# A change to a kernel

A Trainium2 kernel in raw Bass. Each change is traced through the code before it is run; then its result is given, and at the end why.

## The inputs

From the reference program:

~~~python
D_MODEL = 1024
BATCH = 1
SEQ = 1024
DEPTH = 2
CHUNK = 64
N_A_LAYERS = DEPTH // 2
N_B_LAYERS = DEPTH - N_A_LAYERS
SSM_GROUP = 16
N_GROUPS = D_MODEL // SSM_GROUP
SSM_STATE = 64
DT_MIN = 1e-3
DT_MAX = 1e-1
N_HEADS = 8
HEAD_DIM = 64
V_DIM = 2 * HEAD_DIM
ROT_DIM = HEAD_DIM // 4
ROPE_THETA = 500000.0
Q_BLOCK = 128
LAMBDA_INIT_STD = 0.1
FFN_HIDDEN = ((8 * D_MODEL + 3 * 256 - 1) // (3 * 256)) * 256
EPS = 1e-6
kernel_name = "s5_then_shared_kv_diff_attention_trunk"
~~~

The reference program's inputs, by name, type and shape:

~~~text
x: float32 [1, 1024, 1024]
norm_mix_g: float32 [2, 1024]
norm_ffn_g: float32 [2, 1024]
ffn_w1: float32 [2, 1024, 2816]
ffn_w3: float32 [2, 1024, 2816]
ffn_w2: float32 [2, 2816, 1024]
ssm_lam_re: float32 [1, 64, 64]
ssm_lam_im: float32 [1, 64, 64]
ssm_log_dt: float32 [1, 64]
ssm_b_re: float32 [1, 64, 64, 16]
ssm_b_im: float32 [1, 64, 64, 16]
ssm_c_re: float32 [1, 64, 16, 64]
ssm_c_im: float32 [1, 64, 16, 64]
ssm_d: float32 [1, 1024]
ssm_w_glu: float32 [1, 1024, 2048]
kv_norm_g: float32 [1024]
w_kv: float32 [1024, 2048]
attn_w_q: float32 [1, 1024, 1024]
attn_lq1: float32 [1, 64]
attn_lk1: float32 [1, 64]
attn_lq2: float32 [1, 64]
attn_lk2: float32 [1, 64]
attn_subln_g: float32 [1, 128]
attn_w_o: float32 [1, 1024, 1024]
final_norm_g: float32 [1024]
~~~

## The kernel

This version passes the check below. Parts that the changes do not touch are left out, as marked.

~~~python
import math
from contextlib import ExitStack
import concourse.bass as bass
import numpy as np
from concourse import mybir
F32 = mybir.dt.float32
F32R = mybir.dt.float32r
ALU = mybir.AluOpType
ACT = mybir.ActivationFunctionType
AX = mybir.AxisListType
P = 128
L = 1024
# ... lines 13 to 15 left out
FP = F // 256
T = 8
NC = L // T
CH = 16
# ... lines 20 to 25 stand in the diff
VD = 128
EPS = 1e-6
SCALE = 64 ** -0.5
LAM_INIT = 0.8 - 0.6 * math.exp(-0.3)
# ... lines 30 to 33 left out
def trunk(nc, a, out):
    base = (nc.sbuf_base + 31) // 32 * 32
    def sb(name, shape, kb, dt=F32):
        return nc.alloc_sbuf_tensor_at(name, shape, dt, offset=base + int(kb * 1024))
    ident = sb("ident", [P, P], 0)
# ... lines 39 to 47 stand in the diff
    mx = sb("mx", [P, 16], 3.125)
    nb = sb("nb", [P, 16], 3.1875)
    es = sb("es", [P, 16], 3.25)
    er = sb("er", [P, 16], 3.3125)
# ... lines 52 to 75 left out
    e1 = [sb("e1_q0", [P, P], 1), sb("e1_q1", [P, 2 * P], 1.5)] \
        + [sb(f"e1_{n}", [P, L], kb) for n, kb in enumerate((132, 136, 140))] * 2
    e2 = [sb(f"e2_{n}", [P, L], kb) for n, kb in enumerate((144, 196))]
    dg = [sb(f"dg{n}", [P, P], 204 + 0.5 * n) for n in range(4)]
    pt_hi = sb("pt_hi", [P, KT, 256], 172, F32R)
    pt_lo = sb("pt_lo", [P, KT, 256], 180, F32R)
    otf = sb("otf", [P, L], 188)
    osq = sb("osq", [P, L], 192)
# ... lines 84 to 123 stand in the diff
        ps = ctx.enter_context(nc.psum_tensor("ps", [P, 8, 512], F32))
        sem = lambda name: ctx.enter_context(nc.semaphore(name))
        consts_in, params_in, h_in = sem("consts_in"), sem("params_in"), sem("h_in")
        bc_in = sem("bc_in")
        u_in = [sem(f"u_in{k}") for k in range(4)]
        sq_done, part_done, rms_pe, rms_ms, rms_rt, rms_rs = map(
            sem, "sq_done part_done rms_pe rms_ms rms_rt rms_rs".split())
        u_done, u_pool = sem("u_done"), sem("u_pool")
# ... lines 132 to 138 stand in the diff
        a_rdy, b_rdy, c_rdy = sem("a_split"), sem("b_split"), sem("c_split")
        tile, act_ev, dve_ev = sem("tile_done"), sem("act_evacuated"), sem("dve_evacuated")
        sig_done, h_add = sem("sig_done"), sem("h_added")
        hid_h, hid_l = sem("hid_hi_done"), sem("hid_lo_done")
        nsq, nacc, ncol, nms, nrt, nrs, nbc, nf, nhi, nlo = map(
            sem, "n_sq n_acc n_col n_ms n_rt n_rs n_bcast n_full n_hi n_lo".split())
        rot_in, rotp, rsum, rhi, rlo = map(sem, "rot_in rot_permuted rot_sum rot_hi rot_lo".split())
        stored, v_stored = [sem("stored_0"), sem("stored_1")], [sem("v_stored_a"), sem("v_stored_b")]
        lam_d, lam_e, lam_done = sem("lam_d"), sem("lam_e"), sem("lam_done")
        kq_in, v_in = [sem("kq_loaded_0"), sem("kq_loaded_1")], sem("v_loaded")
        vh_done, vl_done = sem("v_hi_done"), sem("v_lo_done")
        sc, masked, mxd, nbd, exd = map(sem, "scores masked max_done negmax exp_done".split())
        er_done, ec_done, p_done = map(sem, "er_done ec_done p_done".split())
        pt_tr, pth, ptl = map(sem, "pt_transposed pt_hi_done pt_lo_done".split())
        pv, oc, oq = sem("pv_done"), sem("o_copied"), sem("o_squared")
        ocol, oms, ort, ors, obc, onfd, onh, onl = map(
            sem, "o_col o_ms o_rt o_rs o_bcast o_full o_hi o_lo".split())
        out_done = [sem("out_done0"), sem("out_done1")]
        kinds = []
        for hf in range(2):
# ... lines 159 to 161 left out
        number = {key: n for n, key in enumerate(kinds)}
        def evacuated(n):
            mine = by_act[kinds[n][0]]
            return (s5_act if mine else s5_dve), sum(by_act[k[0]] == mine for k in kinds[:n + 1])
# ... lines 166 to 173 left out
        A_GLU, A_F0, A_KVQ, A_WO, A_F1 = 4, 12, 12 + FA, 32 + FA, 32 + FA
        D_GLU, D_F0, D_KVQ, D_WO, D_F1 = 4, 12, 12 + FD, 28 + FD, 36 + FD
        block = ctx.enter_context(nc.Block())
# ... lines 177 to 190 stand in the diff
                if not first:
                    sp.wait_ge(split, 2 * n)
                sp.dma_start(t[:, :, :], src).then_inc(loaded, 16)
# ... lines 194 to 199 stand in the diff
            sp.wait_ge(s5_full, len(kinds))
            load(raw_a, chunk("glu_a", 0), a_in, a_rdy, 0, True)
            sp.dma_start(h[:, :, :], a["x_t"]).then_inc(h_in, 16)
            with sp.Fori(1, 4) as i:
# ... lines 204 to 216 left out
            sp.wait_ge(tile, T_KVQ)
            sp.dma_start(cos_t[:, :], a["cos_t"]).then_inc(rot_in, 16)
            sp.dma_start(sin_t[:, :], a["sin_t"]).then_inc(rot_in, 16)
            def store_kq(g, n):
                sp.wait_ge(rlo, 8 * g + n + 1)
# ... lines 222 to 224 left out
            def store_v(c):
                sp.wait_ge(act_ev, A_KVQ + 8 + c + 1)
# ... lines 227 to 247 left out
            sp.wait_ge(stored[0], 32 * 7)
            sp.wait_ge(v_stored[0], 32)
            sp.wait_ge(v_stored[1], 32)
            sp.wait_ge(a_rdy, 2 * N_KVQ + 12)
            sp.wait_ge(b_rdy, 2 * N_KVQ + 12)
# ... lines 253 to 256 left out
            sp.wait_ge(stored[0], 256)
            sp.wait_ge(stored[1], 256)
            sp.wait_ge(tile, T_WO)
            load_kq(1, 1)
            with sp.Fori(0, 3) as j:
                for n in range(2):
                    sp.wait_ge(vl_done, j * 2 + (n + 1))
                    load_v(j * 2 + (n + 1))
                    sp.wait_ge(sc, j * 32 + (16 * n + 16))
                    load_kq(j * 2 + (n + 2), n)
            sp.wait_ge(vl_done, NH - 1)
            load_v(NH - 1)
            sp.wait_ge(sc, 16 * (NH - 1))
# ... lines 270 to 273 left out
            for k in range(KT):
                sp.wait_ge(nf, 24 + k + 1)
                sp.dma_start(out[:, k, :], tmp[k % 2][:, :]).then_inc(out_done[k % 2], 16)
            sp.wait_ge(out_done[0], 16 * KT // 2)
            sp.wait_ge(out_done[1], 16 * KT // 2)
        @block.gpsimd
        def _(pl):
            steps = [0]
            def step(ins):
                steps[0] += 1
                ins.then_inc(pool, 1)
                pl.wait_ge(pool, steps[0])
# ... lines 286 to 318 stand in the diff
                    pl.wait_ge(tile, used)
                view = (lambda t: t[:, x:x + 1, :]) if rows else (lambda t: t[:, :, 128 * x:128 * x + 128])
                one = ones[:, 0:1].unsqueeze(2).to_broadcast(view(raw).shape)
                pl.tensor_tensor(view(w[0]), view(raw), one, ALU.mult).then_inc(w_hi, 1)
                pl.wait_ge(w_hi, hi)
                pl.tensor_tensor(view(w[1]), view(raw), view(w[0]), ALU.subtract).then_inc(ready, 1)
# ... lines 325 to 331 left out
            def ffn(layer, n0, t0, free, hi0):
                ab(n0, free, hi0)
                def c_chunk(i, hi):
                    for x in range(2):
                        split(raw_c, wc, x, c_in, i + layer * FP, c_rdy, i * 12 + (t0 + 1), hi + x,
                              rows=True)
# ... lines 338 to 343 left out
            def kvq_split(n, free, hi, gain, sc):
                for k, (raw, w, loaded, ready) in enumerate(((raw_a, wa, a_in, a_rdy),
# ... lines 346 to 353 left out
                    for x in range(2):
# ... lines 355 to 358 left out
                        pl.tensor_tensor(w_l, v, w_h, ALU.subtract).then_inc(ready, 1)
# ... lines 360 to 372 left out
            def low_x(i):
                pl.wait_ge(onh, i + 1)
                x1, x2 = (x[:, bass.ds(i, 1), :].rearrange("p o c -> p (o c)") for x in (x_lo, x_hi))
                pl.tensor_tensor(x1, onf[:, :], x2, ALU.subtract).then_inc(onl, 1)
# ... lines 377 to 396 left out
        PT_USES = [(q, k0, min(4, q + 1 - k0)) for q in range(8) for k0 in range(0, q + 1, 4)]
        def pt_of(q):
            return [n for n, use in enumerate(PT_USES) if use[0] == q]
        def h_ready(m, k):
            return ((h_add, KT), (dve_ev, D_KVQ - 8 + k + 1), (dve_ev, D_WO + k + 1),
# ... lines 402 to 408 stand in the diff
                    pe.matmul(ps[:, 7, :], same_j[:, :], sq[k % 2][:, 4 * n:4 * n + 4, :],
                              start=(k == 0 and n == 0), stop=(k == 3 and n == 3))\
                        .then_inc(rms_pe if k == 3 and n == 3 else part_done, 1)
            def batch(n, kind, hf, k):
# ... lines 413 to 415 left out
                if n >= 8:
                    pe.wait_ge(*evacuated(n - 8))
                if kind == "wt":
# ... lines 419 to 425 stand in the diff
                        pe.wait_ge(u_done, 1)
                        pe.wait_ge(u_pool, 1)
                    pe.wait_ge(*evacuated(number["wt", hf, k]))
                    for n8 in range(8):
# ... lines 430 to 470 stand in the diff
                    for n4 in range(4):
                        j = 4 * (k % 2) + n4
                        ins = pe.transpose(ps[:, b, P * n4:P * n4 + P], z[:, k // 8, j, P * (k // 2 % 4):P * (k // 2 % 4) + P],
                                           ident[:, :])
                ins.then_inc(s5_full, 1)
            s5_batches(pe, [(kind, hf) for kind in ("wt", "v", "g", "y", "z") for hf in range(2)], batch)
# ... lines 477 to 484 left out
            def two_products(ws, wcols, rows):
                for k in range(KT):
                    pe.wait_ge(nlo, rows + k + 1)
# ... lines 488 to 614 left out
            def turn_p(i, q):
                pe.wait_ge(p_done, i * 8 + (q + 1))
                for n in pt_of(q):
                    _, k0, cnt = PT_USES[n]
# ... lines 619 to 640 left out
            def step(i, q, n, cur, prev):
                if cur:
                    scores(i, q, n)
                if q % 2 == 0 and (cur if q >= 4 else prev):
                    values(i, q // 2 - 2) if q >= 4 else values(i - 1, q // 2 + 2)
                if q == 3 and prev:
                    pe.wait_ge(ors, i)
                    spread(ps, 6, rs, obc)
                if cur if q >= 2 else prev:
                    turn_p(i, q - 2) if q >= 2 else turn_p(i - 1, q + 6)
                if q == 2 and prev:
                    pe.wait_ge(oq, i * 4)
                    for t in range(KT):
                        ins = pe.matmul(ps[:, 7, t:t + 1], osq[:, P * t:P * t + P], ones[:, :],
                                        start=True, stop=True)
                    ins.then_inc(ocol, 1)
# ... lines 657 to 685 left out
        def _(ac):
            steps = [0]
            def step(ins):
                steps[0] += 1
                ins.then_inc(act, 1)
                ac.wait_ge(act, steps[0])
            ac.wait_ge(params_in, 16)
            ac.activation(prm[:, 3, :], prm[:, 2, :], ACT.Exp).then_inc(prm_exp, 1)
            ac.wait_ge(prm_arg, 1)
            ac.activation(prm[:, 6, :], prm[:, 4, :], ACT.Exp).then_inc(prm_exp, 1)
            ac.wait_ge(lam_d, 1)
            ac.activation(lams[:, 0:2], lams[:, 0:2], ACT.Exp).then_inc(lam_e, 1)
            ac.wait_ge(prm_arg, 2)
            ac.activation(prm[:, 9, :], prm[:, 8, :], ACT.Sin).then_inc(prm_sin, 1)
            ac.activation(prm[:, 10, :], prm[:, 8, :], ACT.Sin, scale=0.5).then_inc(prm_sin, 1)
# ... lines 701 to 706 left out
            ac.wait_ge(rms_ms, 1)
            ac.activation(rfull[:, :], rfull[:, :], ACT.Sqrt).then_inc(rms_rt, 1)
            def batch(n, kind, hf, k):
# ... lines 710 to 721 stand in the diff
                                  ps[:, b, :].rearrange("p (q r c) -> p q r c", q=2, r=2), ACT.Copy)\
# ... lines 723 to 737 stand in the diff
                    o = x_hi[:, k // 2, :].rearrange("p (c j) -> p j c", j=T)
                    o = o[:, 4 * (k % 2):4 * (k % 2) + 4, :]
                    ins = ac.activation(o, ps[:, b, :].rearrange("p (j c) -> p j c", j=4), ACT.Copy)
                    ins.then_inc(act_ev, A_GLU) if k == 15 else ins.then_inc(z_hi, 1)
            ac.wait_ge(prm_done, 2)
            ac.activation(gt[:, :, :], ones[:, 0:1].unsqueeze(2).to_broadcast([P, 2 * HP, P]), ACT.Copy,
                          scale=0.0)
# ... lines 745 to 754 left out
            def norm(m):
# ... lines 756 to 763 left out
                if m < 3:
                    for k in range(KT):
                        ac.wait_ge(nf, KT * m + k + 1)
                        ac.activation(x_hi[:, k, :], tmp[k % 2][:, :], ACT.Copy).then_inc(nhi, 1)
            def ffn(layer, t0, d0):
# ... lines 769 to 771 left out
                def high(x, n):
                    ac.wait_ge(dve_ev, n)
                    ac.activation(hid[0][:, x, :], tmp[2][:, :], ACT.Copy).then_inc(hid_h, 1)
# ... lines 775 to 787 left out
            def rotated(g, a0, t0):
                def high(n):
# ... lines 790 to 793 left out
                    ac.activation(rk_hi[n % 2][:, :], rk[n % 2][:, :], ACT.Copy).then_inc(rhi, 1)
                for n in range(8):
                    ac.wait_ge(tile, t0 + n + 1)
                    ac.activation(wide(xk[n % 2][:, :]), two(n % 2), ACT.Copy).then_inc(act_ev, 1)
# ... lines 798 to 801 left out
            for c in range(4):
# ... lines 803 to 805 left out
                ac.activation(stg[c % 2][:, :, :].rearrange("p (b x) c -> p b (x c)", x=2),
                              ps[:, 4 * (c % 2):4 * (c % 2) + 4, :], ACT.Copy).then_inc(act_ev, 1)
# ... lines 808 to 816 left out
            def turned_p(i, q):
# ... lines 818 to 820 left out
                for n in pt_of(q):
                    _, k0, cnt = PT_USES[n]
                    c0 = P * (q % 2)
                    ac.wait_ge(pt_tr, i * 12 + (n + 1))
                    ac.activation(pt_hi[:, k0:k0 + cnt, c0:c0 + P],
                                  ps[:, 4 + n % 2, 0:P * cnt].rearrange("p (k c) -> p k c", c=P),
                                  ACT.Copy).then_inc(pth, 1)
            def outputs(i, b):
# ... lines 829 to 832 left out
                ac.activation(otf[:, 256 * b:256 * b + 256], o, ACT.Copy).then_inc(oc, 1)
                ac.activation(osq[:, 256 * b:256 * b + 256], o, ACT.Square).then_inc(oq, 1)
            def step(i, q, cur, prev):
                if q == 3 and prev:
                    ac.wait_ge(oms, i)
                    ac.activation(rt[:, :], ms[:, :], ACT.Sqrt).then_inc(ort, 1)
                if cur:
                    exps(i, q)
                if q % 2 == 0 and (cur if q >= 4 else prev):
                    outputs(i, q // 2 - 2) if q >= 4 else outputs(i - 1, q // 2 + 2)
                if cur if q >= 2 else prev:
                    turned_p(i, q - 2) if q >= 2 else turned_p(i - 1, q + 6)
                if q == 3 and prev:
                    ac.wait_ge(onfd, i)
                    ac.wait_ge(onfd, 1)
                    ac.activation(x_hi[:, i - 1, :] if isinstance(i, int) else
                                  x_hi[:, bass.ds(i - 1, 1), :].rearrange("p o c -> p (o c)"),
                                  onf[:, :], ACT.Copy).then_inc(onh, 1)
# ... lines 851 to 861 left out
        def _(ve):
            steps = [0]
            def step(ins, wait=True):
                steps[0] += 1
                ins.then_inc(dve, 1)
                if wait:
                    ve.wait_ge(dve, steps[0])
            tt, ts = ve.tensor_tensor, ve.tensor_scalar
# ... lines 870 to 874 left out
            ts(p(7), p(5), 1 / (2 * math.pi), MAGIC, ALU.mult, ALU.add).then_inc(prm_arg, 1)
            ve.wait_ge(prm_arg, 1)
            step(ts(p(7), p(7), -MAGIC, None, ALU.add))
            for n, part_pi in enumerate(TWO_PI):
                step(ve.scalar_tensor_tensor(out=p(8), in0=p(7), scalar=-part_pi,
                                             in1=p(5) if n == 0 else p(8), op0=ALU.mult, op1=ALU.add))
            ts(p(8), p(8), PI_F, -PI_F, ALU.min, ALU.max).then_inc(prm_arg, 1)
            step(tt(p(16), p(0), p(0), ALU.mult), False)
# ... lines 883 to 889 stand in the diff
            ve.wait_ge(prm_exp, 2)
            step(tt(p(11), p(10), p(10), ALU.mult))
            step(ts(p(12), p(11), -2.0, 1.0, ALU.mult, ALU.add))
            step(tt(p(13), p(6), p(12), ALU.mult), False)
            step(tt(p(14), p(6), p(9), ALU.mult))
            step(ts(p(15), p(13), -1.0, None, ALU.add))
            step(tt(p(17), p(15), p(0), ALU.mult), False)
            step(tt(p(18), p(14), p(1), ALU.mult), False)
            step(tt(p(19), p(14), p(0), ALU.mult), False)
            step(tt(p(21), p(15), p(1), ALU.mult))
            step(tt(p(17), p(17), p(18), ALU.add), False)
# ... lines 901 to 948 stand in the diff
                                      ALU.add))
                ts(rfull[:, :], ssq[:, :], 1.0 / D, EPS, ALU.mult, ALU.add).then_inc(rms_ms, 1)
                ve.wait_ge(rms_rt, 1)
                ve.reciprocal(rfull[:, :], rfull[:, :]).then_inc(rms_rs, 1)
                ve.wait_ge(rms_rs, 1)
                tt(u[:, 0:44, :], u[:, 0:44, :], rfull[:, :].unsqueeze(1).to_broadcast([P, 44, NC]),
# ... lines 955 to 977 stand in the diff
                S = st[:, :, :, 1:NC + 1].rearrange("p q i (m r) -> p q i m r", r=R)
                def advance(cur, prev, power, m0, m):
                    a_r, a_i = (pw_8[:, n, power - 1, half] for n in range(2))
                    both = a_r.unsqueeze(2).unsqueeze(3).to_broadcast([P, HP, 2, m])
                    one = a_i.unsqueeze(2).to_broadcast([P, HP, m])
# ... lines 983 to 995 left out
                ve.tensor_copy(ta[:, 0, 0, 0:1], ta[:, 0, 0, 0:1]).then_inc(scan_done, 1)
                ve.wait_ge(scan_done, hf + 1)
            for k in range(16):
                n = number["z", 0, k]
                ve.wait_ge(s5_full, n + 1)
# ... lines 1001 to 1006 left out
            with ve.Fori(0, 4) as i:
                for x in range(2):
# ... lines 1009 to 1013 left out
                    tt(hk, hk, tmp[2][:, :], ALU.add).then_inc(h_add, 1)
                    ve.wait_ge(h_add, i * 2 + (x + 1))
            def accumulated(m, k):
# ... lines 1017 to 1019 left out
                tt(tmp[2][:, :], tmp[2][:, :], tmp[1 - k % 2][:, :], ALU.add).then_inc(nacc, 1)
            def norm(m, gain, k0):
# ... lines 1022 to 1024 left out
                ts(ms[:, :], ps[:, 7, 0:KT], 1.0 / D, EPS, ALU.mult, ALU.add).then_inc(nms, 1)
# ... lines 1026 to 1036 left out
                def low(k):
                    ve.wait_ge(nhi, KT * m + k + 1)
                    tt(x_lo[:, k, :], tmp[k % 2][:, :], x_hi[:, k, :], ALU.subtract).then_inc(nlo, 1)
# ... lines 1040 to 1045 left out
            def ffn(layer, t0, d0, a0):
                n = 2 * FP * layer
                def body(i, last):
                    for x in range(2):
# ... lines 1050 to 1054 left out
                        tt(hid[1][:, x, :], tmp[2][:, :], hid[0][:, x, :], ALU.subtract).then_inc(hid_l, 1)
                        ve.wait_ge(hid_l, i * 2 + (n + 1 + x))
                    for k in range(KT):
                        ve.wait_ge(tile, i * 12 + (t0 + 6 + k) if not last else i * 12 + (t0 + 5 + k))
                        hk = wide(h[:, k, :])
                        tt(hk, hk, two((1, 2, 3, 0)[k % 4]), ALU.add).then_inc(dve_ev, 1)
# ... lines 1061 to 1072 left out
            def rotated(g, a0):
# ... lines 1074 to 1080 left out
                for n in range(8):
# ... lines 1082 to 1089 left out
                    tt(y[:, :], y[:, :], x[:, :], ALU.add).then_inc(rsum, 1)
# ... lines 1091 to 1095 left out
            def maxima(i, q):
                for s in range(2):
# ... lines 1098 to 1104 left out
                    ts(nb[:, n:n + 1], mx[:, n:n + 1], -SCALE, None, ALU.mult).then_inc(nbd, 1)
            def combined(i, q):
# ... lines 1107 to 1115 left out
                ve.scalar_tensor_tensor(out=p1_, in0=p2_, scalar=ec[:, q:q + 1], in1=p1_,
                                        op0=ALU.mult, op1=ALU.add).then_inc(p_done, 1)
            def turned_p(i, q):
                for n in pt_of(q):
                    _, k0, cnt = PT_USES[n]
                    c0 = P * (q % 2)
# ... lines 1122 to 1125 left out
                    tt(pt_lo[:, k0:k0 + cnt, c0:c0 + P],
                       ps[:, 4 + n % 2, 0:P * cnt].rearrange("p (k c) -> p k c", c=P),
                       pt_hi[:, k0:k0 + cnt, c0:c0 + P], ALU.subtract).then_inc(ptl, 1)
            def step_(i, q, cur, prev):
                if q == 3 and prev:
                    ve.wait_ge(ocol, i)
                    ts(ms[:, :], ps[:, 7, 0:KT], 1.0 / VD, EPS, ALU.mult, ALU.add).then_inc(oms, 1)
# ... lines 1133 to 1153 left out
            for k in range(KT):
                ve.wait_ge(tile, T_WO + k + 1)
                hk = wide(h[:, k, :])
                tt(hk, hk, two(k % 4), ALU.add).then_inc(dve_ev, 1)
# ... lines 1158 to 1161 left out
            norm(3, 4, KT - 1)
def kernel(**inputs):
    import concourse.bacc as _bacc
# ... lines 1165 to 1171 stand in the diff
    def tiles(g):
        return g.reshape(KT, P).T
# ... lines 1174 to 1179 stand in the diff
    rest = np.zeros((48, L), np.float32)
    cos_t = np.concatenate([np.cos(ang), np.cos(ang), rest + 1] * 2)
    sin_t = np.concatenate([np.sin(ang), np.sin(ang), rest] * 2)
    perm = np.zeros((P, P), np.float32)
# ... lines 1184 to 1190 stand in the diff
        "same_j": np.kron(np.eye(T), np.ones((CH, CH))).astype(np.float32),
        "ones": np.ones((P, 1), np.float32),
        "gains": np.stack([tiles(i["norm_ffn_g"][0]), tiles(i["kv_norm_g"]), tiles(i["norm_mix_g"][1]),
                           tiles(i["norm_ffn_g"][1]), tiles(i["final_norm_g"])], 1),
        "subg": i["attn_subln_g"][0][:, None],
        "cos_t": cos_t, "sin_t": sin_t, "perm": perm,
        "lamv": np.broadcast_to(np.stack([i[f"attn_{n}"][0] for n in ("lq1", "lk1", "lq2", "lk2")])[None],
                                (P, 4, 64)),
# ... lines 1199 to 1209 stand in the diff
        "w_kvq": cols(np.concatenate([i["w_kv"], i["attn_w_q"][0]], 1)),
        "w_o": cols(i["attn_w_o"][0]),
    }
    for n in range(2):
        data[f"w1_{n}"] = cols(i["ffn_w1"][n])
        data[f"w3_{n}"] = cols(i["ffn_w3"][n])
        data[f"w2_{n}"] = i["ffn_w2"][n].reshape(FP, 2, P, D).transpose(0, 2, 1, 3).reshape(FP, P, 2 * D)
# ... lines 1217 to 1226 left out
~~~

## The check

Each version is built for the chip and then run in the instruction-level simulator with its race detector on. The run must end, and the outputs must be finite and agree with the reference within bounds. A version can fail by a data race, a semaphore race, a deadlock, NaN or inf, wrong values, a read of memory that it has not written, or a refusal by the build. The simulator fills memory that was never written with NaN and refuses most reads of bytes that still belong to an earlier tile.

## Change 1, to the kernel above

~~~diff
--- before.py
+++ after.py
@@ -20,6 +20,7 @@
 NG = D // CH
 NP = NG // 2
 HP = NP // 2
+HG = 2 * HP
 R = 8
 M = NC // R
 NH = 8
@@ -39,9 +40,8 @@
     ones = sb("ones", [P, 1], 0.5)
     gains = sb("gains", [P, 5, KT], 0.53125)
     subg = sb("subg", [P, 1], 0.75)
-    lamv = sb("lamv", [P, 4, 64], 1.5)
-    lamp = sb("lamp", [P, 2, 64], 2.5)
-    lams = sb("lams", [P, 4], 3)
+    sgn = sb("sgn", [P, 1], 0.78125)
+    lams = sb("lams", [P, 4], 207)
     ms = sb("ms", [P, 8], 3.03125)
     rt = sb("rt", [P, 8], 3.0625)
     rs = sb("rs", [P, 8], 3.09375)
@@ -84,40 +84,40 @@
     onf = osq
     vraw = sb("vraw", [P, KT, VD], 200)
     u = sb("u", [P, NG, NC], 172)
-    wr = sb("wr", [P, HP, T, CH], 36)
-    wi = sb("wi", [P, HP, T, CH], 44)
-    cr = sb("cr", [P, HP, T + 1, CH], 52)
-    cn = sb("cn", [P, HP, T + 1, CH], 61)
-    wt = sb("wt", [P, HP, 2, P], 70)
+    tw = sb("tw", [P, HG, T, CH], 36)
+    tc = sb("tc", [P, HG, T + 1, CH], 52)
+    wt = sb("wt", [P, HG, P], 70)
+    st_s = sb("st_s", [P, HG, NC], 70)
     gt = sb("gt", [P, 2 * HP, P], 86)
     st = sb("st", [P, HP, 2, NC + 1], 102)
     z = sb("z", [P, 2, T, D // 2], 119)
-    w4 = sb("w4", [P, HP, 2, 4, 2 * CH], 135)
+    w4 = sb("w4", [P, HG, 4, 2 * CH], 135)
+    lamv = sb("lamv", [P, 4, 64], 135)
+    lamp = sb("lamp", [P, 2, 64], 136)
     ta = sb("ta", [P, HP, 2, M], 151)
     tb = sb("tb", [P, HP, 2, M], 153)
-    b_raw = [sb("b_re", [P, NP, CH], 155), sb("b_im", [P, NP, CH], 157)]
-    c_raw = [sb("c_re", [P, NP, CH], 159), sb("c_im", [P, NP, CH], 161)]
-    ident4 = sb("ident4", [32, P], 171.5)
-    pw_d = sb("pw_d", [P, 2, T + 1, NP], 167)
-    pw_a = sb("pw_a", [P, 2, T + 1, NP], 169.25)
+    b_st, b_sw = sb("b_st", [P, NG, CH], 155), sb("b_sw", [P, NG, CH], 159)
+    c_st, c_sw = sb("c_st", [P, NG, CH], 163), sb("c_sw", [P, NG, CH], 167)
+    ident4 = sb("ident4", [32, P], 206.5)
+    pw = [sb("pw_re", [P, T + 1, NG], 1), sb("pw_im", [P, T + 1, NG], 33.5)]
     pw_8 = sb("pw_8", [P, 2, R, NP], 204)
     d_two = sb("d_two", [32, NG], 206)
     g_two = sb("g_two", [32, NG], 206.25)
-    dd = sb("dd", [32, 2 * HP, 32], 4)
+    dd = sb("dd", [32, HG, 32], 4)
     p1 = sb("p1", [P, HP, T, CH], 8)
     p2 = sb("p2", [P, HP, T, CH], 16)
-    bz4 = [sb("bz4_re", [P, HP, 4, 2, CH], 8),
-           sb("bz4_im", [P, HP, 4, 2, CH], 16)]
-    m1 = sb("m1", [P, HP, T, CH], 24)
-    m2 = sb("m2", [P, HP, T, CH], 70)
-    ssq = sb("ssq", [P, NC], 34)
-    rfull = sb("rfull", [P, NC], 34.5)
-    same_j = sb("same_j", [P, P], 35)
+    bz4 = sb("bz4", [P, HG, 4, 2, CH], 8)
+    m1 = sb("m1", [P, HP // 2, T, CH], 24)
+    m2 = sb("m2", [P, HP // 2, T, CH], 28)
+    ssq = sb("ssq", [P, NC], 32)
+    rfull = sb("rfull", [P, NC], 32.5)
+    same_j = sb("same_j", [P, P], 33)
     perm = sb("perm", [P, P], 3.5)
     sq = [sb("sq0", [P, 16, NC], 119), sb("sq1", [P, 16, NC], 127)]
-    prm = sb("prm", [P, 24, NP], 92)
-    g_b = sb("g_b", [P, NP, CH], 96)
-    pt4 = [sb(f"pt4_{n}", [P, 4, NP], 102 + n) for n in range(4)]
+    prm = sb("prm", [P, 24, NG], 86)
+    g_b = sb("g_b", [P, NG, CH], 92)
+    bt = [sb(f"bt{n}", [P, NG, CH], 70 + 4 * n) for n in range(4)]
+    pt4 = [sb(f"pt4_{n}", [P, 4, NG], 102 + n) for n in range(4)]
     scr_kq = [nc.dram_tensor(name, [2, 2, NH * 64, L], F32).ap() for name in ("k_scratch", "q_scratch")]
     scr_v = nc.dram_tensor("v_scratch", [L, D], F32).ap()
     with ExitStack() as ctx:
@@ -132,7 +132,8 @@
         dve, act, pool = sem("dve_steps"), sem("act_steps"), sem("pool_steps")
         prm_exp, prm_arg, prm_sin, prm_done = map(sem, "prm_exp prm_arg prm_sin prm_done".split())
         w_hi, w_scaled = sem("w_hi_done"), sem("w_scaled")
-        w_tab, c_tab, dd_done = sem("w_tab"), sem("c_tab"), sem("dd_done")
+        w_tab, c_pool, c_dve = sem("w_tab"), sem("c_pool"), sem("c_dve")
+        dd_done, bz_done, sts_act, sts_in = map(sem, "dd_done bz_done sts_act sts_in".split())
         s5_full, s5_act, s5_dve = sem("s5_full"), sem("s5_act"), sem("s5_dve")
         scan_done, z_hi = sem("scan_done"), sem("z_hi_done")
         a_in, b_in, c_in = sem("a_loaded"), sem("b_loaded"), sem("c_loaded")
@@ -177,14 +178,15 @@
         @block.sync
         def _(sp):
             for t, name in ((ident, "ident"), (same_j, "same_j"), (ones, "ones"), (gains, "gains"),
-                            (ident4, "ident4"), (subg, "subg"), (perm, "perm"), (lamv, "lamv")):
+                            (ident4, "ident4"), (subg, "subg"), (perm, "perm"), (lamv, "lamv"),
+                            (sgn, "sgn")):
                 sp.dma_start(t[:], a[name]).then_inc(consts_in, 16)
             sp.dma_start(prm[:, 0:3, :], a["ssm_prm"]).then_inc(params_in, 16)
             for k in range(4):
                 sp.dma_start(u[:, 16 * k:16 * k + 16, :], a["x_u"][:, 16 * k:16 * k + 16, :])\
                     .then_inc(u_in[k], 16)
-            for t, name in ((b_raw[0], "ssm_b_re"), (b_raw[1], "ssm_b_im"), (c_raw[0], "ssm_c_re"),
-                            (c_raw[1], "ssm_c_im"), (g_b, "g_b"), (d_two, "d_two"),
+            for t, name in ((b_st, "ssm_b_st"), (b_sw, "ssm_b_sw"), (c_st, "ssm_c_st"),
+                            (c_sw, "ssm_c_sw"), (g_b, "g_b"), (d_two, "d_two"),
                             (g_two, "g_two")):
                 sp.dma_start(t[:], a[name]).then_inc(bc_in, 16)
             def load(t, src, loaded, split, n, first=False):
@@ -194,6 +196,10 @@
             def chunk(name, i):
                 return a[name][bass.ds(i, 1), :, :].rearrange("o p c -> p (o c)")\
                     .rearrange("p (k c) -> p k c", c=D if name[:2] == "w2" else 256)
+            for hf in range(2):
+                sp.wait_ge(scan_done, hf + 1)
+                sp.dma_start(st_s[64:P, 0:HG:2, :], st[0:64, :, 1, 0:NC]).then_inc(sts_in, 16)
+                sp.dma_start(st_s[0:64, 1:HG:2, :], st[64:P, :, 0, 0:NC]).then_inc(sts_in, 16)
             sp.wait_ge(s5_full, number["y", 1, 7] + 1)
             sp.wait_ge(s5_act, evacuated(number["y", 1, 7])[1])
             load(raw_b, chunk("glu_b", 0), b_in, b_rdy, 0, True)
@@ -286,33 +292,23 @@
             pl.wait_ge(bc_in, 112)
             pl.wait_ge(prm_done, 1)
             for hf in range(2):
-                half = slice(HP * hf, HP * hf + HP)
+                g = slice(HG * hf, HG * hf + HP)
                 shape = [P, HP, T, CH]
-                pr, pi = (pw_a[:, n, 1:T + 1, half].rearrange("p k q -> p q k").unsqueeze(3)
-                          .to_broadcast(shape) for n in range(2))
-                c_r, c_i = (c_raw[n][:, half, :].unsqueeze(2).to_broadcast(shape) for n in range(2))
+                pr, pi = (x[:, T - 1::-1, g].rearrange("p k q -> p q k").unsqueeze(3)
+                          .to_broadcast(shape) for x in pw)
+                c_1, c_2 = (x[:, g, :].unsqueeze(2).to_broadcast(shape) for x in (c_st, c_sw))
                 if hf:
                     pl.wait_ge(s5_full, number["y", 0, 7] + 1)
-                step(pl.tensor_tensor(p1[:, :, :, :], pr, c_r, ALU.mult))
-                step(pl.tensor_tensor(p2[:, :, :, :], pi, c_i, ALU.mult))
-                step(pl.tensor_tensor(cr[:, :, 1:T + 1, :], p1[:, :, :, :], p2[:, :, :, :], ALU.subtract))
-                step(pl.tensor_tensor(p1[:, :, :, :], pi, c_r, ALU.mult))
-                step(pl.tensor_tensor(p2[:, :, :, :], pr, c_i, ALU.mult))
-                step(pl.tensor_tensor(p1[:, :, :, :], p1[:, :, :, :], p2[:, :, :, :], ALU.add))
+                step(pl.tensor_tensor(p1[:, :, :, :], pr, c_1, ALU.mult))
+                step(pl.tensor_tensor(p2[:, :, :, :], pi, c_2, ALU.mult))
+                step(pl.tensor_tensor(tc[:, 0:HP, 1:T + 1, :], p1[:, :, :, :], p2[:, :, :, :], ALU.subtract))
+                pl.tensor_scalar(tc[:, :, 0, :], c_st[:, HG * hf:HG * hf + HG, :], 1.0, None, ALU.mult)\
+                    .then_inc(c_pool, 1)
                 if hf == 0:
                     pl.wait_ge(rms_rs, 1)
                     pl.tensor_tensor(u[:, 44:NG, :], u[:, 44:NG, :],
                                      rfull[:, :].unsqueeze(1).to_broadcast([P, NG - 44, NC]), ALU.mult)\
                         .then_inc(u_pool, 1)
-                    pl.wait_ge(prm_done, 2)
-                step(pl.tensor_scalar(cr[:, :, 0, :], c_raw[0][:, half, :], 1.0, None, ALU.mult))
-                step(pl.tensor_scalar(cn[:, :, 0, :], c_raw[1][:, half, :], -1.0, None, ALU.mult))
-                step(pl.tensor_scalar(cn[:, :, 1:T + 1, :], p1[:, :, :, :], -1.0, None, ALU.mult))
-                for n in range(2):
-                    b = b_raw[n][:, half, :].unsqueeze(2).to_broadcast([P, HP, 4, CH])
-                    pl.tensor_scalar(bz4[n][:, :, :, 0, :], b, 1.0, None, ALU.mult)
-                    ins = pl.memset(bz4[n][:, :, :, 1, :], 0.0)
-                ins.then_inc(c_tab, 1)
             def split(raw, w, x, loaded, n, ready, used, hi, rows=False):
                 pl.wait_ge(loaded, n * 16 + 16)
                 if used is not None:
@@ -402,7 +398,7 @@
                     (dve_ev, D_F1 + FD - 8 + k + 1))[m]
         @block.tensor
         def _(pe):
-            pe.wait_ge(consts_in, 16 * 8)
+            pe.wait_ge(consts_in, 16 * 9)
             for k in range(4):
                 pe.wait_ge(sq_done, k + 1)
                 for n in range(4):
@@ -419,7 +415,7 @@
                     if k == 0:
                         pe.wait_ge(w_tab, hf + 1)
                     for n4 in range(4):
-                        src = (wr, wi)[n4 % 2][:, 2 * k + n4 // 2, :, :].rearrange("p a b -> p (a b)")
+                        src = tw[:, 4 * k + n4, :, :].rearrange("p a b -> p (a b)")
                         ins = pe.transpose(ps[:, b, P * n4:P * n4 + P], src, ident[:, :])
                 elif kind == "v":
                     if k == 0 and hf == 0:
@@ -430,41 +426,33 @@
                         q, ri, gp = 2 * k + n8 // 4, n8 // 2 % 2, n8 % 2
                         c0 = 2 * P * (n8 // 4) + P * ri
                         ins = pe.matmul(ps[64 * gp:64 * gp + 64, b, c0:c0 + P],
-                                        wt[:, q, ri, 64 * gp:64 * gp + 64],
+                                        wt[:, 2 * q + gp, 64 * ri:64 * ri + 64],
                                         u[:, 2 * (HP * hf + q) + gp, :], start=True, stop=True)
                 elif kind == "g":
                     if k == 0:
-                        pe.wait_ge(s5_act, evacuated(number["wt", hf, 0])[1])
-                        pe.wait_ge(c_tab, hf + 1)
+                        pe.wait_ge(c_pool, hf + 1)
+                        pe.wait_ge(c_dve, hf + 1)
+                        pe.wait_ge(bz_done, hf + 1)
                         pe.wait_ge(dd_done, hf + 1)
-                    rows = slice(64 * (k % 2), 64 * (k % 2) + 64)
                     for n4 in range(4):
-                        q, c0 = 4 * (k // 2) + n4, P * n4
-                        g = 2 * q + k % 2
-                        for ri, c in enumerate((cr, cn)):
-                            lhs = w4[rows, q, ri, :, :].rearrange("p a b -> p (a b)")
-                            pe.matmul(ps[:, b, c0 + CH:c0 + P], lhs,
-                                      c[rows, q, 0:T - 1, :].rearrange("p a b -> p (a b)"),
-                                      start=(n4 == 0 and ri == 0), stop=False, skip_group_check=True)
-                            lhs = bz4[ri][rows, q, :, :, :].rearrange("p s a b -> p (s a b)")
-                            pe.matmul(ps[:, b, c0:c0 + CH], lhs, c[rows, q, 0, :], start=False,
-                                      stop=False, skip_group_check=True)
-                        ins = pe.matmul(ps[:, b, c0:c0 + 32],
-                                        ident4[:, :],
-                                        dd[:, g, :], start=False, stop=True, skip_group_check=True)
+                        g, c0 = 4 * k + n4, P * n4
+                        pe.matmul(ps[:, b, c0 + CH:c0 + P], w4[:, g, :, :].rearrange("p a b -> p (a b)"),
+                                  tc[:, g, 0:T - 1, :].rearrange("p a b -> p (a b)"),
+                                  start=(n4 == 0), stop=False, skip_group_check=True)
+                        pe.matmul(ps[:, b, c0:c0 + CH], bz4[:, g, :, :, :].rearrange("p s a b -> p (s a b)"),
+                                  tc[:, g, 0, :], start=False, stop=False, skip_group_check=True)
+                        ins = pe.matmul(ps[:, b, c0:c0 + 32], ident4[:, :], dd[:, g, :], start=False,
+                                        stop=True, skip_group_check=True)
                 elif kind == "y":
                     if k == 0:
-                        pe.wait_ge(scan_done, hf + 1)
+                        pe.wait_ge(sts_in, 32 * hf + 32)
+                        pe.wait_ge(sts_act, hf + 1)
                     pe.wait_ge(*evacuated(number["g", hf, k]))
-                    rows = slice(64 * (k % 2), 64 * (k % 2) + 64)
                     for n4 in range(4):
-                        q = 4 * (k // 2) + n4
-                        g, o = 2 * q + k % 2, ps[:, b, P * n4:P * n4 + P]
-                        pe.matmul(o, u[:, 2 * HP * hf + g, :], gt[:, g, :], start=True, stop=False)
-                        for ri, c in enumerate((cr, cn)):
-                            ins = pe.matmul(o, st[rows, q, ri, 0:NC],
-                                            c[rows, q, 1:T + 1, :].rearrange("p a b -> p (a b)"),
-                                            start=False, stop=(ri == 1))
+                        g, o = 4 * k + n4, ps[:, b, P * n4:P * n4 + P]
+                        pe.matmul(o, u[:, HG * hf + g, :], gt[:, g, :], start=True, stop=False)
+                        ins = pe.matmul(o, st_s[:, g, :], tc[:, g, 1:T + 1, :].rearrange("p a b -> p (a b)"),
+                                        start=False, stop=True)
                 else:
                     if k == 0:
                         pe.wait_ge(*evacuated(number["y", 1, 7]))
@@ -710,12 +698,22 @@
                 b = n % 8
                 if kind == "wt" and k == 0:
                     ac.wait_ge(w_tab, hf + 1)
-                    for ri, w in enumerate((wr, wi)):
-                        ac.activation(w4[:, :, ri, :, :], w[:, :, T - 2:T, :].rearrange("p q a b -> p q (a b)")
-                                      .unsqueeze(2).to_broadcast([P, HP, 4, 2 * CH]), ACT.Copy)
+                    ac.activation(w4[:, :, :, :], tw[:, :, T - 2:T, :].rearrange("p q a b -> p q (a b)")
+                                  .unsqueeze(2).to_broadcast([P, HG, 4, 2 * CH]), ACT.Copy)
+                if kind == "g" and k == 0:
+                    ac.wait_ge(c_pool, hf + 1)
+                    b_ = b_st[:, HG * hf:HG * hf + HG, :].unsqueeze(2).to_broadcast([P, HG, 4, CH])
+                    ac.activation(bz4[:, :, :, 0, :], b_, ACT.Copy)
+                    ac.activation(bz4[:, :, :, 1, :], b_, ACT.Copy, scale=0.0).then_inc(bz_done, 1)
+                if kind == "y" and k == 0:
+                    ac.wait_ge(scan_done, hf + 1)
+                    for n in range(2):
+                        ins = ac.activation(st_s[64 * n:64 * n + 64, n:HG:2, :],
+                                            st[64 * n:64 * n + 64, :, n, 0:NC], ACT.Copy)
+                    ins.then_inc(sts_act, 1)
                 ac.wait_ge(s5_full, n + 1)
                 if kind == "wt":
-                    ac.activation(wt[:, 2 * k:2 * k + 2, :, :].rearrange("p q r c -> p (q r c)"),
+                    ac.activation(wt[:, 4 * k:4 * k + 4, :].rearrange("p g c -> p (g c)"),
                                   ps[:, b, :], ACT.Copy).then_inc(s5_act, 1)
                 elif kind == "v":
                     ac.activation(st[:, 2 * k:2 * k + 2, :, 1:NC + 1],
@@ -723,15 +721,12 @@
                         .then_inc(s5_act, 1)
                 elif kind == "g":
                     src = ps[:, b, :].rearrange("p (g c) -> p g c", g=4)
-                    g0 = 8 * (k // 2) + k % 2
                     for q in range(4):
-                        ins = ac.activation(gt[32 * q:32 * q + 32, g0:g0 + 7:2, 32 * q:P],
+                        ins = ac.activation(gt[32 * q:32 * q + 32, 4 * k:4 * k + 4, 32 * q:P],
                                             src[32 * q:32 * q + 32, :, 0:P - 32 * q], ACT.Copy)
                     ins.then_inc(s5_act, 1)
                 elif kind == "y":
-                    c0 = 32 * 4 * (k // 2)
-                    o = z[:, hf, :, c0:c0 + P].rearrange("p j (s x) -> p s j x", x=32)
-                    o = o[:, :, :, CH * (k % 2):CH * (k % 2) + CH]
+                    o = z[:, hf, :, 64 * k:64 * k + 64].rearrange("p j (s x) -> p s j x", x=CH)
                     ac.activation(o, ps[:, b, :].rearrange("p (s j x) -> p s j x", s=4, x=CH),
                                   ACT.Gelu_apprx_tanh).then_inc(s5_act, 1)
                 else:
@@ -883,7 +878,7 @@
             step(tt(p(17), p(1), p(1), ALU.mult))
             step(tt(p(16), p(16), p(17), ALU.add))
             step(ve.reciprocal(p(20), p(16)))
-            ve.wait_ge(consts_in, 16 * 8)
+            ve.wait_ge(consts_in, 16 * 9)
             step(tt(lamp[:, :, :], lamv[:, 0:4:2, :], lamv[:, 1:4:2, :], ALU.mult))
             ve.tensor_reduce(lams[:, 0:2], lamp[:, :, :], AX.X, ALU.add).then_inc(lam_d, 1)
             ve.wait_ge(prm_sin, 2)
@@ -901,48 +896,50 @@
             step(tt(p(19), p(19), p(21), ALU.subtract))
             step(tt(p(22), p(17), p(20), ALU.mult), False)
             step(tt(p(23), p(19), p(20), ALU.mult))
+            step(ts(p(16), p(22), sgn[:, 0:1], -1.0, ALU.mult, ALU.mult), False)
+            step(ts(p(17), p(23), sgn[:, 0:1], -1.0, ALU.mult, ALU.mult))
             ve.wait_ge(lam_e, 1)
             step(tt(lams[:, 2:3], lams[:, 1:2], lams[:, 0:1], ALU.subtract), False)
             step(ts(subg[:, :], subg[:, :], 1 - LAM_INIT, None, ALU.mult))
             ts(lams[:, 3:4], lams[:, 2:3], -LAM_INIT, None, ALU.add).then_inc(lam_done, 1)
-            def cmul(out, x, y, n):
-                t = [pt4[m][:, 0:n, :] for m in range(4)]
-                yr, yi = (v.to_broadcast([P, n, NP]) for v in y)
+            def cmul(out, x, y, n, width):
+                t = [pt4[m][:, 0:n, 0:width] for m in range(4)]
+                yr, yi = (v.to_broadcast([P, n, width]) for v in y)
                 step(tt(t[0], x[0], yr, ALU.mult), False)
                 step(tt(t[1], x[1], yi, ALU.mult), False)
                 step(tt(t[2], x[0], yi, ALU.mult), False)
                 step(tt(t[3], x[1], yr, ALU.mult))
                 step(tt(out[0], t[0], t[1], ALU.subtract), False)
                 step(tt(out[1], t[2], t[3], ALU.add))
-            dn = lambda k0, k1: [pw_d[:, r, k0:k1, :] for r in range(2)]
+            dn = lambda k0, k1: [pw[r][:, k0:k1, :] for r in range(2)]
             up = lambda k0, k1: [pw_8[:, r, k0:k1, :] for r in range(2)]
-            step(ve.memset(pw_d[:, 0, 8, :], 1.0), False)
-            step(ve.memset(pw_d[:, 1, 8, :], 0.0), False)
-            step(ve.tensor_copy(pw_d[:, 0, 7, :], p(13)), False)
-            step(ve.tensor_copy(pw_d[:, 1, 7, :], p(14)))
-            cmul(dn(6, 7), dn(7, 8), dn(7, 8), 1)
-            cmul(dn(4, 6), dn(6, 8), dn(6, 7), 2)
-            cmul(dn(0, 4), dn(4, 8), dn(4, 5), 4)
-            ve.tensor_copy(pw_a[:, :, :, :], pw_d[:, :, ::-1, :]).then_inc(prm_done, 1)
+            step(ve.memset(pw[0][:, 8, :], 1.0), False)
+            step(ve.memset(pw[1][:, 8, :], 0.0), False)
+            step(ve.tensor_copy(pw[0][:, 7, :], p(13)), False)
+            step(ve.tensor_copy(pw[1][:, 7, :], p(14)))
+            cmul(dn(6, 7), dn(7, 8), dn(7, 8), 1, NG)
+            cmul(dn(4, 6), dn(6, 8), dn(6, 7), 2, NG)
+            cmul(dn(0, 4), dn(4, 8), dn(4, 5), 4, NG)
             ve.wait_ge(bc_in, 112)
-            for n in range(2):
-                step(tt(b_raw[n][:, :, :], b_raw[n][:, :, :], g_b[:, :, :], ALU.mult), n == 1)
+            ts(c_st[:, :, :], c_st[:, :, :], sgn[:, 0:1], None, ALU.mult).then_inc(prm_done, 1)
+            step(tt(b_st[:, :, :], b_st[:, :, :], g_b[:, :, :], ALU.mult), False)
+            step(tt(b_sw[:, :, :], b_sw[:, :, :], g_b[:, :, :], ALU.mult))
             step(tt(d_two[:, :], d_two[:, :], g_two[:, :], ALU.mult))
-            f_r, f_i = (p(n).unsqueeze(2).to_broadcast([P, NP, CH]) for n in (22, 23))
-            t = [x[:, 4 * n:4 * n + 4, :, :].rearrange("p q k c -> p (q k) c")
-                 for n in range(2) for x in (m1, m2)]
-            step(tt(t[0], f_r, b_raw[0][:, :, :], ALU.mult), False)
-            step(tt(t[1], f_i, b_raw[1][:, :, :], ALU.mult), False)
-            step(tt(t[2], f_r, b_raw[1][:, :, :], ALU.mult), False)
-            step(tt(t[3], f_i, b_raw[0][:, :, :], ALU.mult))
-            step(tt(b_raw[0][:, :, :], t[0], t[1], ALU.subtract), False)
-            tt(b_raw[1][:, :, :], t[2], t[3], ALU.add).then_inc(prm_done, 1)
+            f_r, f_i, f_rs, f_is = (p(n).unsqueeze(2).to_broadcast([P, NG, CH]) for n in (22, 23, 16, 17))
+            step(tt(bt[0][:, :, :], f_r, b_st[:, :, :], ALU.mult), False)
+            step(tt(bt[1][:, :, :], f_is, b_sw[:, :, :], ALU.mult), False)
+            step(tt(bt[2][:, :, :], f_rs, b_sw[:, :, :], ALU.mult), False)
+            step(tt(bt[3][:, :, :], f_i, b_st[:, :, :], ALU.mult))
+            step(tt(b_st[:, :, :], bt[0][:, :, :], bt[1][:, :, :], ALU.add), False)
+            tt(b_sw[:, :, :], bt[2][:, :, :], bt[3][:, :, :], ALU.subtract).then_inc(prm_done, 1)
             ve.wait_ge(prm_done, 2)
-            step(ve.tensor_copy(up(0, 1)[0], dn(0, 1)[0]), False)
-            step(ve.tensor_copy(up(0, 1)[1], dn(0, 1)[1]))
-            cmul(up(1, 2), up(0, 1), up(0, 1), 1)
-            cmul(up(2, 4), up(0, 2), up(1, 2), 2)
-            cmul(up(4, 8), up(0, 4), up(3, 4), 4)
+            for r_ in range(2):
+                for n in range(2):
+                    step(ve.tensor_copy(pw_8[64 * n:64 * n + 64, r_, 0, :], pw[r_][64 * n:64 * n + 64, 0, n:NG:2]),
+                         r_ == n == 1)
+            cmul(up(1, 2), up(0, 1), up(0, 1), 1, NP)
+            cmul(up(2, 4), up(0, 2), up(1, 2), 2, NP)
+            cmul(up(4, 8), up(0, 4), up(3, 4), 4, NP)
             def token_rms():
                 ve.wait_ge(rms_pe, 1)
                 step(ve.tensor_reduce(ssq[:, :], ps[:, 7, :].rearrange("p (g c) -> p c g", c=NC), AX.X,
@@ -955,23 +952,41 @@
                    ALU.mult).then_inc(u_done, 1)
             for hf in range(2):
                 half = slice(HP * hf, HP * hf + HP)
+                shape = [P, HP // 2, T, CH]
                 if hf:
-                    ve.wait_ge(s5_full, number["g", 0, 7] + 1)
-                shape = [P, HP, T, CH]
-                pr, pi = (pw_d[:, n, 1:T + 1, half].rearrange("p k q -> p q k").unsqueeze(3)
-                          .to_broadcast(shape) for n in range(2))
-                b_r, b_i = (b_raw[n][:, half, :].unsqueeze(2).to_broadcast(shape) for n in range(2))
-                step(tt(m1[:, :, :, :], pr, b_r, ALU.mult), False)
-                step(tt(m2[:, :, :, :], pi, b_i, ALU.mult))
-                step(tt(wr[:, :, :, :], m1[:, :, :, :], m2[:, :, :, :], ALU.subtract))
-                step(tt(m1[:, :, :, :], pr, b_i, ALU.mult), False)
-                step(tt(m2[:, :, :, :], pi, b_r, ALU.mult))
-                tt(wi[:, :, :, :], m1[:, :, :, :], m2[:, :, :, :], ALU.add).then_inc(w_tab, 1)
-                tt(dd[:, :, :], ident[0:32, 0:32].unsqueeze(1).to_broadcast([32, 2 * HP, 32]),
-                   d_two[:, 2 * HP * hf:2 * HP * hf + 2 * HP].unsqueeze(2).to_broadcast([32, 2 * HP, 32]),
-                   ALU.mult).then_inc(dd_done, 1)
+                    ve.wait_ge(*evacuated(number["wt", 0, 7]))
+                for g0 in range(0, HG, HP // 2):
+                    g = slice(HG * hf + g0, HG * hf + g0 + HP // 2)
+                    pr, pi = (x[:, 1:T + 1, g].rearrange("p k q -> p q k").unsqueeze(3)
+                              .to_broadcast(shape) for x in pw)
+                    b_1, b_2 = (x[:, g, :].unsqueeze(2).to_broadcast(shape) for x in (b_st, b_sw))
+                    step(tt(m1[:, :, :, :], pr, b_1, ALU.mult), False)
+                    step(tt(m2[:, :, :, :], pi, b_2, ALU.mult))
+                    ins = tt(tw[:, g0:g0 + HP // 2, :, :], m1[:, :, :, :], m2[:, :, :, :], ALU.add)
+                    if g0 + HP // 2 < HG:
+                        step(ins)
+                ins.then_inc(w_tab, 1)
+                ve.wait_ge(w_tab, hf + 1)
                 if hf == 0:
                     token_rms()
+                else:
+                    ve.wait_ge(s5_full, number["g", 0, 7] + 1)
+                tt(dd[:, :, :], ident[0:32, 0:32].unsqueeze(1).to_broadcast([32, HG, 32]),
+                   d_two[:, HG * hf:HG * hf + HG].unsqueeze(2).to_broadcast([32, HG, 32]),
+                   ALU.mult).then_inc(dd_done, 1)
+                if hf:
+                    ve.wait_ge(s5_full, number["y", 0, 7] + 1)
+                for g0 in range(HP, HG, HP // 2):
+                    g = slice(HG * hf + g0, HG * hf + g0 + HP // 2)
+                    pr, pi = (x[:, T - 1::-1, g].rearrange("p k q -> p q k").unsqueeze(3)
+                              .to_broadcast(shape) for x in pw)
+                    c_1, c_2 = (x[:, g, :].unsqueeze(2).to_broadcast(shape) for x in (c_st, c_sw))
+                    step(tt(m1[:, :, :, :], pr, c_1, ALU.mult), False)
+                    step(tt(m2[:, :, :, :], pi, c_2, ALU.mult))
+                    ins = tt(tc[:, g0:g0 + HP // 2, 1:T + 1, :], m1[:, :, :, :], m2[:, :, :, :], ALU.subtract)
+                    if g0 + HP // 2 < HG:
+                        step(ins)
+                ins.then_inc(c_dve, 1)
                 if hf == 0:
                     step(ve.memset(st[:, :, :, 0:1], 0.0))
                 ve.wait_ge(*evacuated(number["v", hf, 7]))
@@ -1165,7 +1180,7 @@
     from concourse.bass_utils import run_bass_kernel_spmd as _run
     i = {k: np.asarray(v) for k, v in inputs.items()}
     def states(x):
-        return x.reshape(NP, P).T
+        return np.concatenate([x.T] * 2, 0)
     def cols(w):
         k, n = w.shape
         return w.reshape(k // P, P, n // 256, 256).transpose(2, 1, 0, 3).reshape(n // 256, P, -1)
@@ -1174,6 +1189,8 @@
     x = i["x"][0]
     lr, li = states(i["ssm_lam_re"][0]), states(i["ssm_lam_im"][0])
     dt = states(np.broadcast_to(i["ssm_log_dt"][0][:, None], (NG, 64)))
+    b_re, b_im = (i[f"ssm_b_{n}"][0].transpose(1, 0, 2) for n in ("re", "im"))
+    c_re, c_im = (i[f"ssm_c_{n}"][0].transpose(2, 0, 1) for n in ("re", "im"))
     pos = np.arange(L, dtype=np.float32)
     freq = np.float32(500000.0) ** (-np.arange(8, dtype=np.float32) * np.float32(2.0) / np.float32(16))
     ang = (freq[:, None] * pos[None, :]).astype(np.float32)
@@ -1184,7 +1201,6 @@
     for d in range(8):
         for r0 in (0, 64):
             perm[r0 + d + 8, r0 + d], perm[r0 + d, r0 + d + 8] = -1, 1
-    g_mix = i["norm_mix_g"][0].reshape(NP, 2, 1, CH)
     data = {
         "ident": np.eye(P, dtype=np.float32),
         "ident4": np.tile(np.eye(32, dtype=np.float32), (1, 4)),
@@ -1199,11 +1215,10 @@
         "ssm_prm": np.stack([lr, li, dt], 1),
         "x_u": x.reshape(NC, T, NG, CH).transpose(1, 3, 2, 0).reshape(P, NG, NC),
         "x_t": x.T.reshape(KT, P, L).transpose(1, 0, 2),
-        "ssm_b_re": i["ssm_b_re"][0].reshape(NP, P, CH).transpose(1, 0, 2),
-        "ssm_b_im": i["ssm_b_im"][0].reshape(NP, P, CH).transpose(1, 0, 2),
-        "ssm_c_re": i["ssm_c_re"][0].transpose(0, 2, 1).reshape(NP, P, CH).transpose(1, 0, 2),
-        "ssm_c_im": i["ssm_c_im"][0].transpose(0, 2, 1).reshape(NP, P, CH).transpose(1, 0, 2),
-        "g_b": np.broadcast_to(g_mix, (NP, 2, 64, CH)).reshape(NP, P, CH).transpose(1, 0, 2),
+        "ssm_b_st": np.concatenate([b_re, b_im]), "ssm_b_sw": np.concatenate([b_im, b_re]),
+        "ssm_c_st": np.concatenate([c_re, c_im]), "ssm_c_sw": np.concatenate([c_im, c_re]),
+        "g_b": np.broadcast_to(i["norm_mix_g"][0].reshape(1, NG, CH), (P, NG, CH)),
+        "sgn": np.concatenate([np.ones((64, 1), np.float32), -np.ones((64, 1), np.float32)]),
         "d_two": np.concatenate([i["ssm_d"][0].reshape(NG, CH).T] * 2, 0),
         "g_two": np.concatenate([i["norm_mix_g"][0].reshape(NG, CH).T] * 2, 0),
         "glu_a": cols(i["ssm_w_glu"][0][:, :D]), "glu_b": cols(i["ssm_w_glu"][0][:, D:]),
~~~

### Trace

1. Hunks in order.
 - Constants: HG = 2*HP = 32.
 - Allocation: sgn is new; lams, lamv, lamp and ident4 move. tw/tc replace wr/wi/cr/cn, st_s shares offset 70 with wt, bz4 shares 8-24 KB with p1/p2, and pw replaces pw_d/pw_a.
 - Semaphores: c_tab becomes c_pool and c_dve; bz_done, sts_act and sts_in are new.
 - SP: a ninth constant, renamed B/C loads, four st_s DMAs.
 - GpSimd: half of tc.
 - PE: the wt, v, g and y operands are re-indexed.
 - ACT: w4, bz4 and st_s writes, evacuation shapes.
 - DVE: parameters, tw, and the other half of tc.
 - Host: stacked re/im layouts.

2. Map, KB per partition. pw_re is 9*64*4 = 2304 B, so 1-3.25. It covers ms, rt, rs, mx and nb, which belong to the later norms and attention. p1 8-16, p2 16-24, bz4 (32*4*2*16*4 = 16384 B) 8-24, m1 24-28, m2 28-32, ssq 32, rfull 32.5, same_j 33-33.5, pw_im 33.5-35.75, tw 36-52, tc (18432 B) 52-70, wt/st_s 70-86, gt 86-102, st 102-118.125, z 119-151, w4 135-151, b/c 155-171, u 172-204, pw_8 204-206, d_two/g_two to 206.5, ident4 to 207, lams 16 B more. The end is 211984 B above base against 212992 B for 208 KiB, leaving 1008 B for the base. Lines 52-75 are left out, so their buffers cannot be compared.

3. Counts. consts_in: eight old tensors plus sgn make 9; PE and DVE both wait for `16 * 9`. bc_in: b_st, b_sw, c_st, c_sw, g_b, d_two, g_two make 7, so 112.

4. Is the B algebra right? `ts(p(16), p(22), sgn[:, 0:1], -1.0, ...)` gives -fr on the top half and +fr on the bottom; p(17) gives -fi and +fi. b_st becomes fr*bre - fi*bim on top and fr*bim + fi*bre below. b_sw becomes -im on top and re below. tw = pr*b_st + pi*b_sw then yields re over im. p(16) and p(17) are rewritten only after the p(23) step has waited.

5. The C side: c_st times sgn is [cre; -cim], c_sw is [cim; cre]. pr*c_st - pi*c_sw gives re over -im. `x[:, T - 1::-1, g]` takes indices 7 to 0, which are powers 1 to 8. GpSimd writes groups 0-15 of tc and power 0 of all 32; DVE writes groups 16-23 and 24-31. PE's g waits on c_pool, c_dve, bz_done and dd_done.

6. Does bz4 clobber p1/p2 while GpSimd still reads them? ACT waits `c_pool, hf + 1`, raised after all stepped p1/p2 reads. For hf=1 GpSimd rewrites p1 only after `s5_full, number["y", 0, 7] + 1`, by when the g0 reads of bz4 are over.

7. gt's zero fill covers prm and g_b: ACT waits `prm_done, 2`, raised by the last bt subtraction, after every prm read. lamp lies under w4: ACT waited on lam_d before its w4 write. bt lies under wt, whose first evacuation follows w_tab and so follows the bt reads.

8. tw for hf=1 now waits only `evacuated(number["wt", 0, 7])`. The transposes are finished by then. ACT's w4 copy of tw comes ahead of that evacuation on ACT, whose queue is strict FIFO by the Trainium skill's PSUM page. The w4 write for hf=1 is in ACT's stream. Whether y0 comes before wt1 depends on lines 159-161, left out.

9. st_s layout: ACT copies re of even groups to partitions 0-63 and im of odd groups to 64-127. The DMAs carry st[0:64, :, 1] to 64:P of even groups and st[64:P, :, 0] to 0:64 of odd groups. That matches tc. Each half adds 32 to sts_in, and `32 * hf + 32` waits for both.

10. Now the waits around that copy on ACT. At the top, `b = n % 8`. Then:
 `if kind == "y" and k == 0:` / `ac.wait_ge(scan_done, hf + 1)` / `for n in range(2):` ... `ins.then_inc(sts_act, 1)`, followed by `ac.wait_ge(s5_full, n + 1)`.
 The signature is `def batch(n, kind, hf, k)`. The `for` is a plain statement, not a comprehension, so it rebinds the parameter. After the loop n is 1 and the wait emitted is s5_full >= 2, whatever the batch number.

11. Is s5_full >= 2 enough by luck? s5_full rises by one per PE batch. By scan_done 1 all wt0 and v0 batches have been evacuated, so the count is at least 16, and the wait passes at once. b was computed before the loop and stays correct, so ACT's Gelu reads the proper bank `ps[:, b, :]`, but unguarded.

12. Does another line order PE's y matmuls before this read? PE at k == 0 waits `sts_in`, then `sts_act, hf + 1`, then `evacuated(number["g", hf, k])`. sts_act is raised by the st_s copy immediately ahead of the Gelu, so PE cannot start y k=0 before it. From there PE's matmul into bank b and ACT's Gelu of bank b have no wait between them in either direction. The s5_act increment of the Gelu is not what PE waits on for this batch.

13. Trips: y k=0 of hf=0 and of hf=1 are both hit. At k=1 to 7 the block is skipped, n is the true batch number and the wait is sound; so are wt, v and g, whose blocks do not rebind n. By the usual timing the Gelu runs while PE is still waiting for the two DMAs, so z for groups 0-3 would come from leftover bank contents. On another schedule PE's write meets the read. The Trainium skill's PSUM page says TensorE writing and ScalarE reading one bank and quadrant at once raises a collision, and asks for a semaphore guard per bank.

14. Remaining: dd for hf=1 waits for g0; tc's DVE half waits for y0; SP's scan_done waits precede only loads needed later. No wait cycle appears in the printed lines.

15. Ranking. The rebinding of n is certain in the emitted instructions and leaves PE's write and ACT's read of one PSUM bank unordered on every schedule. Wrong z values would follow if it went unreported, but the race detector should report the unordered pair first. The forecast is a data race at the first y batch.

Verdict before the run: it fails with a data race (chance of passing: 3 in 100).

### Result

The version failed with a data race.

~~~text
PsumBankConflict: PSUM bank conflict (core 0): PE WRITE(ps) and the earlier Activation READ(ps) both use PSUM bank 0, partitions 0-31, and nothing orders them: the earlier instruction is Activation instruction #65 and engine PE is only synchronized with Activation instructions through #64.
Prior Instruction I-6291 : ACT Activation wait:S[s5_full]>=2 out=[dt.float32@z_123_set:[[8192, 128], [16, 4], [512, 8], [1, 16]]] in=[dt.float32@ps_set:[[4096, 128], [1, 512]], 0, 1, 0] func=ActivationFunctionType.Gelu_apprx_tanh  update:S[s5_act]++1
Current Instruction I-1217 :  PE Matmult wait:S[s5_act]>=17 out=[dt.float32@ps_set:[[4096, 128], [1, 128]]] in=[dt.float32@gt_121_set:[[4096, 128], [1, 128]], dt.float32@u_116_set:[[8192, 128], [1, 128]]] start_tensor_calc=True stop_tensor_calc=False tile_size=(128, 128) tile_position=(0, 0) 
~~~

## Trying a fix

Steps 10 to 13 found this fault. The message's Activation instruction #65 waits for `s5_full` >= 2, which is the rebound n of 1 plus 1, and reads bank 0 with Gelu, while the PE Matmult on `gt` and `u`, waiting `s5_act` >= 17, writes that bank unordered. The copy loop needs a name of its own.

~~~diff
--- before.py
+++ after.py
@@ -708,7 +708,7 @@
                 if kind == "y" and k == 0:
                     ac.wait_ge(scan_done, hf + 1)
-                    for n in range(2):
-                        ins = ac.activation(st_s[64 * n:64 * n + 64, n:HG:2, :],
-                                            st[64 * n:64 * n + 64, :, n, 0:NC], ACT.Copy)
+                    for r_ in range(2):
+                        ins = ac.activation(st_s[64 * r_:64 * r_ + 64, r_:HG:2, :],
+                                            st[64 * r_:64 * r_ + 64, :, r_, 0:NC], ACT.Copy)
                     ins.then_inc(sts_act, 1)
                 ac.wait_ge(s5_full, n + 1)
~~~

With the loop variable renamed, n stays the batch number, so both first y batches wait for their own `s5_full` count before the Gelu reads the bank. PE waits for `sts_act` raised ahead of that wait, so no cycle arises. No count or allocation changes. The remaining risk is a second fault hidden behind the first: `st_s` shares bytes with `wt`, several buffers moved beside left-out ones, and the order of the batches rests on left-out lines. Chance of passing: 66 in 100.

The patched version passed the check.

The pass confirms that, with n kept, the wait orders the Gelu after PE's y batch for both halves, and that no second fault shows in this check; the patched version was not run on a chip. The patch cures the fault: the stacked `st_s` copy stays, no semaphore is added, and the only order gained is the one that the Gelu needs. The printed `for n in range(2):` loops in other helpers rebind no batch number that a later wait uses.

## Why change 1 failed

The deciding rule comes from the code: Python's `for` rebinds a parameter of the function it stands in, and a wait value is computed when its line runs. Before the change ACT's `batch` had no plain loop over n, so every wait followed the batch number.

A chip would be harmed: by the code the Gelu may read the bank before the y product is in it, and the Trainium skill's PSUM page says that a TensorE write meeting a ScalarE read in one bank and quadrant raises a collision.

The trace in hindsight. Steps 10 to 12 decided it and hold. The recounts hold too: lams ends at 207 * 1024 + 16 = 211984 B, bc_in is 7 * 16 = 112, consts_in is 9 * 16 = 144, and wt and v of one half give 8 + 8 batches. Step 8 left the order of y0 and wt1 to left-out lines, and step 2 left the buffers of lines 52 to 75 uncompared. The patched version's pass, with only the loop variable renamed, shows no fault there or in the algebra and overlaps of steps 4 to 9 for the simulator, not for a chip.

To carry over. When a change adds a Python loop inside a helper that builds instructions, check that its variable does not rebind a parameter or other name that a later wait value, bank or slice in that helper uses. Compute the wait as built after the loop, here for the first y batch of each half.
